# A change to a kernel

A Trainium2 kernel in Tile. Each change is traced through the code before it is run; then its result is given, and at the end why.

## The inputs

From the reference program:

~~~python
D_MODEL = 1024
BATCH = 1
SEQ = 512
DEPTH = 1
CHUNK = 128
MLP_GROUPS = 8
MLP_GROUP_DIM = 128
MLP_WIDTH = MLP_GROUPS * MLP_GROUP_DIM
WINDOW = 128
N_Q_HEADS = 16
N_KV_HEADS = 2
HEAD_DIM = 64
Q_PER_KV = N_Q_HEADS // N_KV_HEADS
ATTN_WIDTH = N_Q_HEADS * HEAD_DIM
KV_WIDTH = N_KV_HEADS * HEAD_DIM
N_BRANCHES = 2
SPLITS = (2 * MLP_WIDTH,
          2 * MLP_WIDTH + ATTN_WIDTH,
          2 * MLP_WIDTH + ATTN_WIDTH + KV_WIDTH,
          2 * MLP_WIDTH + ATTN_WIDTH + 2 * KV_WIDTH)
IN_COLS = 2 * MLP_WIDTH + ATTN_WIDTH + 2 * KV_WIDTH + N_BRANCHES * D_MODEL
PEER_HEADS = 8
PEER_NKEYS = 128
PEER_EXPERTS = PEER_NKEYS * PEER_NKEYS
PEER_TOPK = 16
PEER_QDIM = 256
PEER_HALF = PEER_QDIM // 2
PEER_BLOCK = 128
ALPHA = (2.0 * DEPTH) ** 0.25
BETA = (8.0 * DEPTH) ** -0.25
LN_EPS = 1e-5
N_MOD = 6
kernel_name = 'hybrid_gmlp_swa_peer_block'
_drawn_inputs = setup_inputs
def setup_inputs(seed: int = 0) -> dict:
    key = jax.random.key(seed)
    ks = jax.random.split(key, 24)
    nrm = lambda k, shape, s: jax.random.normal(k, shape, jnp.float32) * s
    L, D = DEPTH, D_MODEL
    return {
        'x': nrm(ks[0], (BATCH, SEQ, D), 1.0),
        'c': nrm(ks[1], (BATCH, D), 1.0),
        'w_ada': nrm(ks[2], (L, D, N_MOD * D), 0.1 * D ** -0.5),
        'b_ada': nrm(ks[3], (L, N_MOD * D), 0.02),
        'w_in': nrm(ks[4], (L, D, IN_COLS), D ** -0.5),
        'lnv_g': 1.0 + nrm(ks[5], (L, MLP_WIDTH), 0.02),
        'lnv_b': nrm(ks[6], (L, MLP_WIDTH), 0.02),
        'w_spatial': nrm(ks[7], (L, MLP_GROUPS, CHUNK, CHUNK), CHUNK ** -0.5),
        'b_spatial': 1.0 + nrm(ks[8], (L, MLP_GROUPS, CHUNK), 0.1),
        'attn_sinks': nrm(ks[9], (L, N_Q_HEADS), 0.5),
        'w_proj_a': nrm(ks[10], (L, MLP_WIDTH, D), BETA * MLP_WIDTH ** -0.5),
        'w_proj_b': nrm(ks[11], (L, ATTN_WIDTH, D), BETA * ATTN_WIDTH ** -0.5),
        'w_out': nrm(ks[12], (L, D, D), BETA * D ** -0.5),
        'ln1_g': 1.0 + nrm(ks[13], (L, D), 0.02),
        'ln1_b': nrm(ks[14], (L, D), 0.02),
        'w_pq': nrm(ks[15], (L, D, PEER_HEADS * PEER_QDIM), D ** -0.5),
        'sub_keys1': nrm(ks[16], (L, PEER_HEADS, PEER_NKEYS, PEER_HALF), PEER_HALF ** -0.5),
        'sub_keys2': nrm(ks[17], (L, PEER_HEADS, PEER_NKEYS, PEER_HALF), PEER_HALF ** -0.5),
        'peer_u': nrm(ks[18], (L, PEER_EXPERTS, D), D ** -0.5),
        'peer_v': nrm(ks[19], (L, PEER_EXPERTS, D), BETA * PEER_HEADS ** -0.5),
        'ln2_g': 1.0 + nrm(ks[20], (L, D), 0.02),
        'ln2_b': nrm(ks[21], (L, D), 0.02),
    }
def setup_inputs(seed=0):
    import zlib
    import numpy as np
    out = dict(_drawn_inputs(seed))
    spreads = {}
    factors = {'b_ada': 3.206,
     'lnv_g': 33.676,
     'lnv_b': 32.658,
     'b_spatial': 4.131,
     'attn_sinks': 152.515,
     'ln2_g': 25.683,
     'ln2_b': 23.953,
     'w_proj_b': 3.41}
    for name, (base, spread) in spreads.items():
        noise = np.random.default_rng([zlib.crc32(name.encode()), seed]).standard_normal(out[name].shape)
        drawn = base * np.exp(spread * noise) if base else spread * noise
        out[name] = __import__('jax').numpy.asarray(drawn.astype(out[name].dtype))
    for name, factor in factors.items():
        out[name] = (out[name] * factor).astype(out[name].dtype)
    return out
~~~

## The kernel

This version passes the check below. Parts that the changes do not touch are left out, as marked.

~~~python
from contextlib import ExitStack
import concourse.bass as bass
import concourse.tile as tile
from concourse import mybir
from concourse._compat import with_exitstack
from concourse.masks import make_identity
F32 = mybir.dt.float32
F32R = mybir.dt.float32r
F16 = mybir.dt.float16
I32 = mybir.dt.int32
U32 = mybir.dt.uint32
AF = mybir.ActivationFunctionType
ALU = mybir.AluOpType
AX = mybir.AxisListType
P = 128
D = 1024
S = 512
NK = D // P
NT = S // P
ALPHA = 2.0 ** 0.25
EPS = 1e-5
NEG = -3.4028234663852886e38
DENSE = 3
SD = DENSE * P
TG = 16
NTAIL = 4
FPOOL = {0: 2, 1: 2, 2: 0, DENSE: 0}
UPUMP = 1.1
GUV = 2.9
GU = 0
NPRE = 2
PLO = 1
QPUMP = 5.5
GPUMP = 5
VDLY = 3
NRES = 21
GR = 1.8
NEV = 8
EXPD = 3
class Split:
    def __init__(self, hi, lo):
        self.hi, self.lo = hi, lo
    def __getitem__(self, idx):
        return Split(self.hi[idx], self.lo[idx])
@with_exitstack
def block_kernel(ctx, tc, I, out):
    nc = tc.nc
    PS = bass.MemoryType.PSUM
    def mm3(ps, pairs):
        n = len(pairs)
        for i, (l, r) in enumerate(pairs):
            nc.tensor.matmul(ps, l.hi, r.hi, start=(i == 0), stop=False)
            nc.tensor.matmul(ps, l.hi, r.lo, start=False, stop=False)
            last = nc.tensor.matmul(ps, l.lo, r.hi, start=False, stop=(i == n - 1))
        return last
    const = ctx.enter_context(tc.tile_pool(name="const", bufs=1, reuse_waits="tile"))
    ident = const.tile([P, P], F32, name="ident")
    make_identity(nc, ident)
    ones = const.tile([P, P], F32, name="ones")
    nc.gpsimd.memset(ones, 1.0)
    eps = const.tile([P, 1], F32, name="eps")
    nc.gpsimd.memset(eps, EPS)
    mod = const.tile([P, 48], F32, name="mod")
    badac = const.tile([P, 48], F32, name="badac")
    nc.scalar.dma_start(badac, I["b_ada"])
    ln1c = const.tile([P, 2, NK], F32, name="ln1c")
    nc.scalar.dma_start(ln1c, I["ln1c"])
    G2c = const.tile([P, NK], F32, name="G2c")
    B2c = const.tile([P, NK], F32, name="B2c")
    dram = ctx.enter_context(tc.tile_pool(name="dram", bufs=1, space=bass.MemoryType.DRAM))
    NCH = P
    Gpad = dram.tile([SD // TG, P * NCH * TG + 1024], F32, name="Gd")
    Gd = Gpad[:, 0:P * NCH * TG].rearrange("g (p i t) -> g p i t", p=P, i=NCH)
    Ad = dram.tile([NCH, P, SD], F32, name="Ad")
    rowsD = dram.tile([4, D], F32, name="rowsD")
    keep = ctx.enter_context(tc.tile_pool(name="keep", bufs=1, reuse_waits="tile"))
    def big(pool, tag, nm, dt=F32R):
        return pool.tile([P, NK, S], dt, name=nm, tag=tag, bufs=1)
    def ln_stats(pool, src, nm):
        st = pool.tile([P, 2, 6], F32, name=f"st{nm}", tag="lnst", bufs=2)
        for hh in range(2):
            nc.vector.bn_stats(st[:, hh, :], src[:, hh * 512:(hh + 1) * 512])
        mv = pool.tile([P, 2], F32, name=f"mv{nm}", tag="lnmv", bufs=2)
        nc.vector.bn_aggr(mv, st)
        rs = pool.tile([P, 1], F32, name=f"rs{nm}", tag="lnrs", bufs=2)
        nc.scalar.activation(rs, mv[:, 1:2], AF.Sqrt, bias=eps)
        nc.vector.reciprocal(rs, rs)
        return mv, rs
    def ln_apply(pool, dst, src, nm):
        mv, rs = ln_stats(pool, src, nm)
        nc.vector.tensor_scalar(dst, src, mv[:, 0:1], rs, op0=ALU.subtract, op1=ALU.mult)
    with ExitStack() as fr:
        fp = fr.enter_context(tc.tile_pool(name="fp", bufs=1, reuse_waits="tile"))
        wp = fr.enter_context(tc.tile_pool(name="wp", bufs=1, reuse_waits="tile"))
        def load_split(src, nm):
            raw = wp.tile([P, NK * P], F32, name=f"raw{nm}", tag="raw", bufs=4)
            nc.sync.dma_start(raw, src)
            hi = wp.tile([P, NK, P], F32R, name=f"whi{nm}", tag="whi", bufs=2)
            lo = wp.tile([P, NK, P], F32R, name=f"wlo{nm}", tag="wlo", bufs=2)
            hf = hi.rearrange("p k c -> p (k c)")
            nc.scalar.activation(hf, raw, AF.Copy)
            nc.vector.tensor_sub(lo.rearrange("p k c -> p (k c)"), raw, hf.bitcast(F32))
            return Split(hi, lo)
        def load_split_wide(src, nm, tags):
            w = Split(big(fp, tags[0], f"wwhi{nm}"), big(fp, tags[1], f"wwlo{nm}"))
            for j in range(4):
                raw = wp.tile([P, 2, 512], F32, name=f"raww{nm}_{j}", tag="raw", bufs=4)
                nc.sync.dma_start(raw, src[:, 2 * j:2 * j + 2, :])
                js = slice(2 * j, 2 * j + 2)
                nc.scalar.activation(w.hi[:, js, :], raw, AF.Copy)
                nc.vector.tensor_sub(w.lo[:, js, :], raw, w.hi[:, js, :].bitcast(F32))
            return w
        cs = wp.tile([P, D], F32, name="cs")
        crow = wp.tile([1, D], F32, name="crow", tag="raw", bufs=4)
        nc.sync.dma_start(crow, I["c"].unsqueeze(0))
        pmm = fr.enter_context(tc.tile_pool(name="pmm", bufs=1, space=PS, reuse_waits="tile"))
        psc = pmm.tile([P, D], F32, name="psc", tag="ss", bufs=1)
# ... lines 118 to 121 left out
        def mod_chunk(j):
            wa = wp.tile([P, D], F32, name=f"wa{j}", tag="raw", bufs=4)
            nc.sync.dma_start(wa, I["w_ada"][j])
            nc.vector.scalar_tensor_tensor(wa, wa, 1.0, cs, op0=ALU.mult, op1=ALU.mult,
                                           accum_out=mod[:, j:j + 1])
        hT = Split(big(keep, "A", "hThi"), big(keep, "B", "hTlo"))
        def bank(tag, bufs, nm):
            return pmm.tile([P, 512], F32, name=nm, tag=tag, bufs=bufs)
        def proj_T(w, act, nm):
            ps = bank("mm", 3, nm)
            mm3(ps, [(w[:, k, :], act[:, k, :]) for k in range(NK)])
            return ps
        wf4 = Split(big(fp, "C", "w4hi"), big(fp, "D", "w4lo"))
        xt = big(fp, "F", "xt", F32)
        raw4 = fp.tile([P, 4, NK, P], F32, name="raw4", tag="G", bufs=1)
        early = []
        def early_w(i, src):
            raw = raw4[:, i]
            nc.sync.dma_start(raw, src.rearrange("p (k c) -> p k c", k=NK))
            w = wf4[:, :, i * P:(i + 1) * P]
            nc.scalar.activation(w.hi, raw, AF.Copy)
            nc.gpsimd.tensor_sub(w.lo, raw, w.hi.bitcast(F32))
            early.append((w, bank("mm", 3, f"pse{i}") if i < 3 else bank("tr", 2, f"pse{i}")))
        def early_w2(j, tag):
            early.append((load_split(I["w_q"][j], f"q{j}"), bank(*tag, f"psq{j}")))
        first = [I["w_k"], I["w_v"], I["w_q"][0], I["w_q"][1]]
        for k in range(NK):
            mod_chunk(k)
            mod_chunk(8 + k)
            if k % 2 == 0:
                nc.sync.dma_start(xt[:, k:k + 2, :], I["xT"][:, k:k + 2, :])
            if k < 4:
                early_w(k, first[k])
            elif k < 6:
                early_w2(k - 2, ("tr", 2) if k == 4 else ("po", 1))
            nc.vector.tensor_add(mod[:, k:k + 1], mod[:, k:k + 1], badac[:, k:k + 1])
            nc.vector.tensor_scalar(mod[:, 8 + k:9 + k], mod[:, 8 + k:9 + k], badac[:, 8 + k:9 + k], 1.0,
                                    op0=ALU.add, op1=ALU.add)
            ht = wp.tile([P, S], F32, name=f"ht{k}", tag="ht", bufs=2)
            nc.scalar.activation(ht, xt[:, k, :], AF.Identity, scale=mod[:, 8 + k:9 + k], bias=mod[:, k:k + 1])
            nc.scalar.activation(hT.hi[:, k, :], ht, AF.Copy)
            nc.vector.tensor_sub(hT.lo[:, k, :], ht, hT.hi[:, k, :].bitcast(F32))
        for k in range(NK):
            for w, ps in early:
                nc.tensor.matmul(ps, w.hi[:, k, :], hT.hi[:, k, :], start=(k == 0), stop=False)
                nc.tensor.matmul(ps, w.hi[:, k, :], hT.lo[:, k, :], start=False, stop=False)
                nc.tensor.matmul(ps, w.lo[:, k, :], hT.hi[:, k, :], start=False, stop=(k == NK - 1))
        att = ExitStack()
        ap_ = att.enter_context(tc.tile_pool(name="att", bufs=1, reuse_waits="tile"))
        kd = [ap_.tile([P, S], F32, name=f"kd{i}") for i in range(2)]
        ps = early[0][1]
        nc.scalar.copy(kd[0][0:64, :], ps[0:64, :])
        nc.scalar.copy(kd[1][64:128, :], ps[64:128, :])
        nc.gpsimd.dma_start(kd[0][64:128, :], kd[0][0:64, :])
        nc.gpsimd.dma_start(kd[1][0:64, :], kd[1][64:128, :])
        vT = ap_.tile([P, S], F32, name="vT", tag="pc", bufs=2)
        nc.scalar.copy(vT, early[1][1])
        qT = big(keep, "E", "qT", F32)
        for j in range(NK):
            ps = early[2 + j][1] if j < 4 else proj_T(load_split(I["w_q"][j], f"q{j}"), hT, f"psq{j}")
            nc.scalar.activation(qT[:, j, :], ps, AF.Copy, scale=0.125)
        vn = ap_.tile([P, NT, P], F32, name="vn")
        ps = bank("tr", 2, "psvn")
# ... lines 185 to 187 left out
        mcur = ap_.tile([P, P], F32, name="mcur")
        nc.gpsimd.affine_select(mcur, ones, pattern=[[-1, P]], compare_op=ALU.is_ge, fill=0.0, base=0,
                                channel_multiplier=1)
        mcurT = ap_.tile([P, P], F32, name="mcurT")
        nc.gpsimd.affine_select(mcurT, ones, pattern=[[1, P]], compare_op=ALU.is_ge, fill=0.0, base=0,
                                channel_multiplier=-1)
        mcur_i = ap_.tile([P, 4, P], I32, name="mcur_i")
        for j in range(4):
            nc.vector.tensor_copy(mcur_i[:, j, :], mcur)
        sink = ap_.tile([P, 16], F32, name="sink")
        nc.scalar.dma_start(sink, I["sinks"].partition_broadcast(P))
        oT = Split(big(fp, "C", "oThi"), big(fp, "D", "oTlo"))
        def attn_group(n, gh):
            nm = f"{n}_{gh}"
            kv = gh // 2
            sm = ap_.tile([P, 4, P], F32, name=f"sm{nm}", tag="sm", bufs=2)
            pss = pmm.tile([P, 4, 256], F32, name=f"pss{nm}", tag="ss", bufs=1)
            for i in range(4):
                h = 4 * gh + 2 * (i % 2) + i // 2
                r0 = 64 * (h % 2)
                lq = qT[r0:r0 + 64, h // 2, n * P:(n + 1) * P]
                if n > 0:
                    nc.tensor.matmul(pss[:, i, :], lq, kd[kv][r0:r0 + 64, (n - 1) * P:(n + 1) * P],
                                     start=True, stop=True)
                else:
                    nc.tensor.matmul(pss[:, i, P:], lq, kd[kv][r0:r0 + 64, 0:P], start=True, stop=True)
            if n > 0:
                nc.scalar.copy(sm, pss[:, :, 0:P])
            else:
                nc.gpsimd.memset(sm, NEG)
            nc.vector.copy_predicated(sm, mcur_i, pss[:, :, P:])
            st = ap_.tile([P, 4, 4], F32, name=f"ast{nm}", tag="ast", bufs=2)
            m, nm_, z, es = (st[:, i, :] for i in range(4))
            sk = sink[:, 4 * gh:4 * gh + 4]
            nc.vector.tensor_reduce(m, sm, AX.X, ALU.max)
            nc.vector.tensor_max(m, m, sk)
            nc.vector.tensor_scalar(nm_, m, -1.0, None, op0=ALU.mult)
            nc.vector.tensor_sub(es, sk, m)
            nc.scalar.activation(es, es, AF.Exp)
            for i in range(4):
                nc.scalar.activation(sm[:, i, :], sm[:, i, :], AF.Exp, bias=nm_[:, i:i + 1],
                                     accum_out=z[:, i:i + 1])
            nc.vector.tensor_add(z, z, es)
            nc.vector.reciprocal(z, z)
            nc.vector.tensor_mul(sm, sm, z.unsqueeze(2).to_broadcast([P, 4, P]))
            pt = bank("tr", 2, f"pt{nm}")
            for i in range(4):
                nc.tensor.transpose(pt[:, i * P:(i + 1) * P], sm[:, i, :], ident)
            ptv = pt.rearrange("p (h q) -> p h q", h=4)
            pc = ap_.tile([P, 4, P], F32, name=f"pc{nm}", tag="pc", bufs=2)
            nc.vector.tensor_mul(pc, ptv, mcurT.unsqueeze(1).to_broadcast([P, 4, P]))
            po = bank("po", 1, f"po{nm}")
            vs = slice(kv * 64, kv * 64 + 64)
            if n > 0:
                pp = ap_.tile([P, 4, P], F32, name=f"pp{nm}", tag="pp", bufs=2)
                nc.vector.tensor_sub(pp, ptv, pc)
            for par in range(2):
                o = po[par * 64:par * 64 + 64, 0:256].rearrange("p (a q) -> p a q", a=2)
                nc.tensor.matmul(o, vn[:, n, vs], pc[:, 2 * par:2 * par + 2, :], start=True, stop=(n == 0))
                if n > 0:
                    nc.tensor.matmul(o, vn[:, n - 1, vs], pp[:, 2 * par:2 * par + 2, :], start=False, stop=True)
            pv = po[:, 0:256].rearrange("p (a q) -> p a q", a=2)
            dst = (slice(None), slice(2 * gh, 2 * gh + 2), slice(n * P, (n + 1) * P))
            nc.scalar.copy(oT.hi[dst], pv)
            nc.vector.tensor_sub(oT.lo[dst], pv, oT.hi[dst].bitcast(F32))
        vln = fp.tile([P, NT, D], F32, name="vln", tag="F", bufs=1)
        w = None
        for n in range(NT):
            for gh in range(4):
                attn_group(n, gh)
                u = 4 * n + gh
                if u % 8 == 0:
                    w = load_split_wide(I["w_gv"][u // 8], f"gv{u // 8}", ("G", "H"))
                if u % 2 == 1:
                    t = (u % 8) // 2
                    ps = bank("mm", 3, f"psgv{u}")
                    mm3(ps, [(hT[:, k, t * P:(t + 1) * P], w[:, k, :]) for k in range(NK)])
                    nc.scalar.activation(vln[:, t, (u // 8) * 512:(u // 8) * 512 + 512], ps, AF.Gelu)
        att.close()
        sp_ = ExitStack()
        sp = sp_.enter_context(tc.tile_pool(name="sp", bufs=1, reuse_waits="tile"))
        lnv = sp.tile([P, 2, D], F32, name="lnv")
        nc.sync.dma_start(lnv, I["lnv"].partition_broadcast(P))
        bsr = sp.tile([P, 8, P], F32, name="bsr")
        nc.sync.dma_start(bsr, I["b_sp"].partition_broadcast(P))
        wst = sp.tile([P, 8, P], F32, name="wst")
        nc.sync.dma_start(wst, I["w_sp"])
        nc.gpsimd.affine_select(wst, wst, pattern=[[0, 8], [1, P]], compare_op=ALU.is_ge, fill=0.0, base=0,
                                channel_multiplier=-1)
        uT = big(keep, "E", "uT", F32)
        for j in range(NK):
            ps = proj_T(load_split(I["w_u"][j], f"u{j}"), hT, f"psu{j}")
            nc.scalar.activation(uT[:, j, :], ps, AF.Gelu)
            if j % 2 == 0:
                t = j // 2
                ln_apply(sp, vln[:, t, :], vln[:, t, :], f"v{t}")
                nc.vector.tensor_mul(vln[:, t, :], vln[:, t, :], lnv[:, 0, :])
                nc.vector.tensor_add(vln[:, t, :], vln[:, t, :], lnv[:, 1, :])
        aT = Split(big(fp, "G", "aThi"), big(fp, "H", "aTlo"))
        for g in range(8):
# ... lines 288 to 291 left out
            mx = sp.tile([P, NT, P], F32, name=f"mx{g}", tag="mx", bufs=2)
            nc.vector.tensor_add(mx, ps.rearrange("p (c t) -> p c t", c=NT),
                                 bsr[:, g, :].unsqueeze(1).to_broadcast([P, NT, P]))
            mf = mx.rearrange("p c t -> p (c t)")
            nc.vector.tensor_mul(mf, mf, uT[:, g, :])
            nc.scalar.activation(aT.hi[:, g, :], mf, AF.Copy)
            nc.vector.tensor_sub(aT.lo[:, g, :], mf, aT.hi[:, g, :].bitcast(F32))
        sp_.close()
        gp = fr.enter_context(tc.tile_pool(name="gp", bufs=1, reuse_waits="tile"))
        part = big(keep, "E", "part", F32)
        for j in range(NK):
            ps = proj_T(load_split(I["w_gate"][8 + j], f"gb{j}"), hT, f"psgb{j}")
            gt = gp.tile([P, S], F32, name=f"gb{j}", tag="g", bufs=2)
            nc.scalar.activation(gt, ps, AF.Sigmoid)
            for i in range(16 + 4 * j, 20 + 4 * j):
# ... lines 307 to 309 left out
        nc.vector.tensor_add(mod[:, 16:48], mod[:, 16:48], badac[:, 16:48])
        nc.vector.tensor_scalar(mod[:, 16:24], mod[:, 16:24], 1.0, None, op0=ALU.add)
        nc.vector.tensor_scalar(mod[:, 32:48], mod[:, 32:48], 1.0, None, op0=ALU.add)
        nc.vector.tensor_mul(G2c, ln1c[:, 0, :], mod[:, 32:40])
        nc.vector.tensor_mul(B2c, ln1c[:, 1, :], mod[:, 32:40])
        nc.vector.tensor_add(B2c, B2c, mod[:, 24:32])
        mT = Split(fp.tile([P, NK, S], F32R, name="mThi", tag="F", bufs=1),
                   gp.tile([P, NK, S], F32R, name="mTlo"))
        m4 = gp.tile([P, 4, NK], F32, name="m4")
        for i, src in enumerate((mod[:, 16:24], mod[:, 40:48], G2c, B2c)):
            nc.vector.tensor_copy(m4[:, i, :], src)
        pst = bank("tr", 2, "pst")
        nc.tensor.transpose(pst[0:32, 0:P], m4.rearrange("p a k -> p (a k)"), ident)
        m4t = gp.tile([32, P], F32, name="m4t")
        nc.scalar.copy(m4t, pst[0:32, 0:P])
        nc.sync.dma_start(rowsD.rearrange("a (k c) -> (a k) c", k=NK), m4t)
        gt1r = gp.tile([P, D], F32, name="gt1r")
        nc.sync.dma_start(gt1r, rowsD[0].partition_broadcast(P))
        wo = [None, None]
        for j in range(NK):
            if j == 4:
                wo[0] = load_split_wide(I["w_out"][0], "wo0", ("C", "D"))
            ps = proj_T(load_split(I["w_gate"][j], f"ga{j}"), hT, f"psga{j}")
            gt = gp.tile([P, S], F32, name=f"ga{j}", tag="g", bufs=2)
            nc.scalar.activation(gt, ps, AF.Sigmoid)
            ps = proj_T(load_split(I["w_pa"][j], f"pa{j}"), aT, f"pspa{j}")
            mt = gp.tile([P, S], F32, name=f"mt{j}", tag="mt", bufs=2)
            nc.vector.tensor_mul(mt, ps, gt)
            nc.vector.tensor_add(mt, mt, part[:, j, :])
            nc.scalar.activation(mT.hi[:, j, :], mt, AF.Copy)
            nc.vector.tensor_sub(mT.lo[:, j, :], mt, mT.hi[:, j, :].bitcast(F32))
        wo[1] = load_split_wide(I["w_out"][1], "wo1", ("G", "H"))
        xhat = keep.tile([P, NT, D], F32, name="xhat", tag="E", bufs=1)
        h2T = Split(big(keep, "A", "h2Thi"), big(keep, "B", "h2Tlo"))
        def early_U(i):
            w = load_split(I["uT"][i], f"U{i}")
            ps = pmm.tile([P, D], F32, name=f"psU{i}", tag="ss", bufs=1)[:, 0:SD]
            mm3(ps, [(w[:, k, :], h2T[:, k, 0:SD]) for k in range(NK)])
            a = gp.tile([P, S], F32, name=f"act{i}", tag="mt", bufs=2)[:, 0:SD]
            nc.scalar.activation(a, ps, AF.Gelu)
            nc.sync.dma_start(Ad[i], a)
        for hh in range(2):
            for t in range(NT):
                ps = bank("mm", 3, f"pso{hh}{t}")
                mm3(ps, [(mT[:, k, t * P:(t + 1) * P], wo[hh][:, k, :]) for k in range(NK)])
                if hh == 1 and t == NT - 1:
                    for i in range(NPRE):
                        early_U(i)
                z = xhat[:, t, hh * 512:(hh + 1) * 512]
                xr = gp.tile([P, 512], F32, name=f"xr{hh}{t}", tag="xr", bufs=2)
                nc.sync.dma_start(xr, I["x"][t * P:(t + 1) * P, hh * 512:(hh + 1) * 512])
                nc.vector.tensor_mul(z, ps, gt1r[:, hh * 512:(hh + 1) * 512])
                nc.vector.scalar_tensor_tensor(z, xr, ALPHA, z, op0=ALU.mult, op1=ALU.add)
# ... lines 363 to 365 left out
                for kh in range(2):
                    pt = bank("tr", 2, f"ptx{t}{kh}")
                    hf = gp.tile([P, 4, P], F32, name=f"hf{t}{kh}", tag="hf", bufs=2)
# ... lines 369 to 371 left out
                    for k4 in range(4):
                        k = 4 * kh + k4
                        if k < NEV:
                            nc.scalar.activation(hf[:, k4, :], pt[:, k4 * P:(k4 + 1) * P], AF.Identity,
                                                 scale=G2c[:, k:k + 1], bias=B2c[:, k:k + 1])
                        else:
                            nc.vector.tensor_scalar(hf[:, k4, :], pt[:, k4 * P:(k4 + 1) * P], G2c[:, k:k + 1],
                                                    B2c[:, k:k + 1], op0=ALU.mult, op1=ALU.add)
                    dst = (slice(None), slice(4 * kh, 4 * kh + 4), slice(t * P, (t + 1) * P))
                    nc.scalar.activation(h2T.hi[dst], hf, AF.Copy)
                    nc.vector.tensor_sub(h2T.lo[dst], hf, h2T.hi[dst].bitcast(F32))
    pw = ctx.enter_context(tc.tile_pool(name="pw", bufs=1, reuse_waits="tile"))
    actp = ctx.enter_context(tc.tile_pool(name="actp", bufs=1, reuse_waits="tile"))
    gat = ctx.enter_context(tc.tile_pool(name="gat", bufs=1, reuse_waits="tile"))
    pu = ctx.enter_context(tc.tile_pool(name="pu", bufs=1, space=PS, reuse_waits="tile"))
    last = {}
    def behind(ins, other):
        tc.add_manual_dep(ins.ins, other.ins.name,
                          mybir.DependencyInfo(mybir.DependencyClass.NoSync, mybir.DependencyReason.DATA))
    def paced(ins):
        behind(ins, last["dve"])
    def load_split2(src, nm, pool=None):
        raw = pw.tile([P, NK * P], F32, name=f"raw{nm}", tag="raw", bufs=4)
        last["dma"] = nc.sync.dma_start(raw, src)
        hi = (pool or pw).tile([P, NK * P], F32R, name=f"hi{nm}", tag="hi", bufs=1 if pool else 3)
        lo = (pool or pw).tile([P, NK * P], F32R, name=f"lo{nm}", tag="lo", bufs=1 if pool else 3)
        h = nc.scalar.activation(hi, raw, AF.Copy)
        if "expn" in last:
            last["expn"] -= 1
            if last["expn"] == 0:
                behind(last["exp"], h)
        if last.get("pool"):
            last["pool_lo"] = nc.gpsimd.tensor_sub(lo, raw, hi.bitcast(F32))
        else:
            last["dve"] = nc.vector.tensor_sub(lo, raw, hi.bitcast(F32))
        return Split(hi, lo)
    i1s = gat.tile([P, NT, P], F32, name="i1s")
    i2s = gat.tile([P, NT, P], F32, name="i2s")
    gs = gat.tile([P, NT, P], F32, name="gs")
    scs = gat.tile([P, NT, P], F32, name="scs")
    bg = []
    credit = [0.0]
    def pump(us):
        credit[0] += us
        while credit[0] > 0 and bg:
            try:
                credit[0] -= next(bg[0])
            except StopIteration:
                bg.pop(0)
    def raw_row(nm):
        return pw.tile([P, D], F32, name=nm, tag="raw", bufs=4)
    h2n = gat.tile([P, D], F32, name="h2n", tag="facc0", bufs=1)
    def rows_x1():
        g2r, b2r = raw_row("g2r"), raw_row("b2r")
        nc.sync.dma_start(g2r, rowsD[2].partition_broadcast(P))
        nc.sync.dma_start(b2r, rowsD[3].partition_broadcast(P))
        nc.vector.tensor_mul(h2n, xhat[:, DENSE, :], g2r)
        nc.vector.tensor_add(h2n, h2n, b2r)
        yield 2.4
        g1, b1 = raw_row("g1"), raw_row("b1")
        nc.sync.dma_start(g1, I["ln1r"][0].partition_broadcast(P))
        nc.sync.dma_start(b1, I["ln1r"][1].partition_broadcast(P))
        for t in range(NT):
            nc.vector.tensor_mul(xhat[:, t, :], xhat[:, t, :], g1)
            nc.vector.tensor_add(xhat[:, t, :], xhat[:, t, :], b1)
            yield 2.4
    tk = ExitStack()
    tp = tk.enter_context(tc.tile_pool(name="tp", bufs=1, reuse_waits="tile"))
    pq = tk.enter_context(tc.tile_pool(name="pq", bufs=1, space=PS, reuse_waits="tile"))
    sall = tp.tile([P, 16, NT, P], F32, name="sall")
    subk = tp.tile([P, 2, 8, P], F32, name="subk")
    nc.sync.dma_start(subk, I["subk"])
    io16i = tp.tile([P, 16], I32, name="io16i")
    nc.gpsimd.iota(io16i, pattern=[[1, 16]], base=0, channel_multiplier=0)
    io16 = tp.tile([P, 16, P], F16, name="io16")
    nc.vector.tensor_copy(io16, io16i.unsqueeze(2).to_broadcast([P, 16, P]))
    ioi = tp.tile([P, P], I32, name="ioi")
    nc.gpsimd.iota(ioi, pattern=[[1, P]], base=0, channel_multiplier=0)
    io = gat.tile([P, P, 2], F16, name="io")
    nc.vector.tensor_copy(io, ioi.unsqueeze(2).to_broadcast([P, P, 2]))
    def query(h, half):
        nm = f"{h}_{half}"
        w = load_split2(I["w_pq"][2 * h + half], f"pq{nm}")
        ps = pu.tile([P, S], F32, name=f"psq{nm}", tag="mm", bufs=2)
        wv = Split(w.hi.rearrange("p (k c) -> p k c", k=NK), w.lo.rearrange("p (k c) -> p k c", k=NK))
        mm3(ps, [(wv[:, k, :], h2T[:, k, :]) for k in range(NK)])
        qt = tp.tile([P, S], F32, name=f"qt{nm}", tag="qt", bufs=2)
        nc.scalar.copy(qt, ps)
        return qt
    def scores(h, half, qt):
        pss = pq.tile([P, NT, P], F32, name=f"pssc{h}_{half}", tag="s", bufs=2)
        for t in range(NT):
            nc.tensor.matmul(pss[:, t, :], qt[:, t * P:(t + 1) * P], subk[:, half, h, :], start=True, stop=True)
        nc.scalar.copy(sall[:, 2 * h + half, :, :], pss)
    def top16(vals, idx, src, n, nm):
        nc.vector.max(vals[:, 0:8], src)
        nc.vector.max_index(idx[:, 0:8], vals[:, 0:8], src)
        rest_ = tp.tile([P, n], F32, name=f"rst{nm}", tag=f"rst{n}", bufs=2)
        nc.vector.match_replace(rest_, vals[:, 0:8], src, NEG)
        nc.vector.max(vals[:, 8:16], rest_)
        nc.vector.max_index(idx[:, 8:16], vals[:, 8:16], rest_)
    def topk(nm, n, src, dst):
        def tl(what, shape, dt):
            return tp.tile(shape, dt, name=f"{what}{nm}", tag=f"{what}_{n}", bufs=2 if n == DENSE else 1)
# ... lines 476 to 499 left out
        for i, to in ((0, i1s), (1, i2s)):
# ... lines 501 to 514 left out
    def softmax():
        lanes = NT * 8
        s3, g3 = (a.rearrange("p t (h k) -> p (t h) k", k=16) for a in (scs, gs))
        nc.vector.tensor_tensor(g3, s3, s3[:, :, 0:1].to_broadcast([P, lanes, 16]), op=ALU.subtract)
        last["exp"] = nc.scalar.activation(gs, gs, AF.Exp)
        last["expn"] = EXPD
        z = tp.tile([P, lanes], F32, name="z")
        nc.vector.tensor_reduce(z, g3, AX.X, ALU.add)
        nc.vector.reciprocal(z, z)
        nc.vector.tensor_mul(g3, g3, z.unsqueeze(2).to_broadcast([P, lanes, 16]))
        yield 1.9
    def topk_head(h):
        return topk(f"h{h}_", DENSE, lambda half, j: sall[:, 2 * h + half, j, :],
                    lambda a: a[:, 0:DENSE, 16 * h:16 * h + 16])
    def topk_last():
        return topk("l_", 8, lambda half, j: sall[:, 2 * j + half, DENSE, :],
                    lambda a: a[:, DENSE, :].rearrange("p (h k) -> p h k", h=8))
    def spread():
        gb = ExitStack()
        gpool = gb.enter_context(tc.tile_pool(name="gpool", bufs=1, reuse_waits="tile"))
        pg = gb.enter_context(tc.tile_pool(name="pg", bufs=1, space=PS, reuse_waits="tile"))
        shp = [P, TG // 2, P, 2]
        for t in range(DENSE):
            pt = pg.tile([P, 3, P], F32, name=f"ptg{t}", tag="ptg", bufs=1)
            for i, src in enumerate((i1s, i2s, gs)):
                nc.tensor.transpose(pt[:, i, :], src[:, t, :], ident)
            iT = gpool.tile([P, 2, P], F16, name=f"iT{t}", tag="iT", bufs=2)
            nc.scalar.copy(iT, pt[:, 0:2, :])
            gT = gpool.tile([P, 2, P], F16, name=f"gT{t}", tag="gT", bufs=2)
# ... lines 544 to 547 left out
            for q in range(P // TG):
                nm = f"{t}_{q}"
                def tok(a, n=TG):
                    return (a[:, q * TG:q * TG + n].rearrange("p (a b) -> p a b", b=2).unsqueeze(2)
                            .to_broadcast([P, n // 2, P, 2]))
                oh = [gpool.tile(shp, F16, name=f"oh{i}_{nm}", tag=f"oh{i}", bufs=2) for i in range(3)]
# ... lines 554 to 560 left out
                stg = gpool.tile([P, NCH, TG], F32, name=f"stg{nm}", tag="stg", bufs=2)
                for b in range(TG // 4):
                    ps = pg.tile([P, 4, P], F32, name=f"psg{nm}_{b}", tag="psg", bufs=5)
# ... lines 564 to 568 left out
                    nc.scalar.activation(stg[:, :, 4 * b:4 * b + 4], ps.rearrange("p t i -> p i t"), AF.Copy,
                                         scale=1.0 / 32768.0)
                c0, n = res["first"], len(res["ids"])
                sl = slice(t * P + q * TG, t * P + (q + 1) * TG)
                if n:
                    nc.vector.tensor_mul(res["tile"][:, 0:n, sl], res["tile"][:, 0:n, sl], stg[:, c0:c0 + n, :])
                if n < NRES:
                    nc.vector.tensor_copy(res["tile"][:, n:NRES, sl], stg[:, c0 + n:c0 + NRES, :])
                res["spread"] = sl.stop
                for lo, hi in ((0, c0), (c0 + NRES, NCH)):
                    nc.sync.dma_start(Gd[t * (P // TG) + q][:, lo:hi, :], stg[:, lo:hi, :])
                yield 0.5
        gb.close()
    wg = gat.tile([P, P], F32, name="wg")
    def gather():
        idx = gat.tile([P, P], I32, name="idx")
        nc.vector.scalar_tensor_tensor(idx, i1s[:, DENSE, :], 128.0, i2s[:, DENSE, :], op0=ALU.mult, op1=ALU.add)
        for s in range(P):
            rows = gat.tile([P, D], F32, name=f"ru{s}", tag="rows", bufs=4)
            d = nc.gpsimd.indirect_dma_start(out=rows, out_offset=None, in_=I["peer_u"],
                                             in_offset=bass.IndirectOffsetOnAxis(ap=idx[:, s:s + 1], axis=0))
            if s < 8:
                behind(d, last["pool_lo"])
            paced(nc.vector.scalar_tensor_tensor(rows, rows, 1.0, h2n, op0=ALU.mult, op1=ALU.mult,
                                                 accum_out=wg[:, s:s + 1]))
            yield 1.2
        facc = [gat.tile([P, D], F32, name=f"facc{i}", tag=f"facc{i}", bufs=1) for i in range(2)]
        nc.scalar.activation(wg, wg, AF.Gelu)
        nc.vector.tensor_mul(wg, wg, gs[:, DENSE, :])
        yield 0.2
        for s in range(P):
            rows = gat.tile([P, D], F32, name=f"rv{s}", tag="rows", bufs=4)
            nc.gpsimd.indirect_dma_start(out=rows, out_offset=None, in_=I["peer_v"],
                                         in_offset=bass.IndirectOffsetOnAxis(ap=idx[:, s:s + 1], axis=0))
            fa = facc[s % 2]
            if s < 2:
                nc.vector.tensor_scalar(fa, rows, wg[:, s:s + 1], None, op0=ALU.mult)
            else:
                paced(nc.vector.scalar_tensor_tensor(fa, rows, wg[:, s:s + 1], fa, op0=ALU.mult, op1=ALU.add))
            yield 1.2
        nc.vector.tensor_add(facc[0], facc[0], facc[1])
        yield 1.2
        finish(DENSE, [facc[0][:, 0:512], facc[0][:, 512:1024]])
        yield 10
    def U_resident(i):
        w = load_split2(I["uT"][i], f"U{i}")
        ps = pu.tile([P, SD], F32, name=f"psU{i}", tag="mm", bufs=2)
        wv = Split(w.hi.rearrange("p (k c) -> p k c", k=NK), w.lo.rearrange("p (k c) -> p k c", k=NK))
        last["U"] = mm3(ps, [(wv[:, k, :], h2T[:, k, 0:SD]) for k in range(NK)])
        slot, n = res["tile"][:, len(res["ids"]), :], res["spread"]
        if n < SD:
            nc.scalar.activation(slot[:, n:], ps[:, n:], AF.Gelu)
        if n:
            a = actp.tile([P, SD], F32, name=f"act{i}", tag="act", bufs=4)
            nc.scalar.activation(a[:, 0:n], ps[:, 0:n], AF.Gelu)
            nc.vector.tensor_mul(slot[:, 0:n], slot[:, 0:n], a[:, 0:n])
        res["ids"].append(i)
    def U_chunk(i, keep_act):
        w = load_split2(I["uT"][i], f"U{i}")
        ps = pu.tile([P, SD], F32, name=f"psU{i}", tag="mm", bufs=2)
        wv = Split(w.hi.rearrange("p (k c) -> p k c", k=NK), w.lo.rearrange("p (k c) -> p k c", k=NK))
        last["U"] = mm3(ps, [(wv[:, k, :], h2T[:, k, 0:SD]) for k in range(NK)])
        a = actp.tile([P, SD], F32, name=f"act{i}", tag="act", bufs=4)
        nc.scalar.activation(a, ps, AF.Gelu)
        if not keep_act:
            nc.sync.dma_start(Ad[i], a)
        return a
    def finish(t, halves):
        vp, rows = vs["lp"], vs["rows"]
        z = xhat[:, t, :]
        tmp = vp.tile([P, D], F32, name=f"fin{t}", tag="fin", bufs=1)
        for hh in range(2):
            hs = slice(hh * 512, (hh + 1) * 512)
            nc.vector.tensor_mul(tmp[:, hs], halves[hh], rows[0][:, hs])
            nc.vector.scalar_tensor_tensor(z[:, hs], z[:, hs], ALPHA, tmp[:, hs], op0=ALU.mult, op1=ALU.add)
        mv, rs = ln_stats(vp, z, f"o{t}")
        if FPOOL[t]:
            nmu = vp.tile([P, 1], F32, name=f"nmu{t}", tag="nmu", bufs=2)
            nc.scalar.activation(nmu, mv[:, 0:1], AF.Copy, scale=-1.0)
        for hh in range(2):
            hs = slice(hh * 512, (hh + 1) * 512)
            if hh < 2 - FPOOL[t]:
                nc.vector.scalar_tensor_tensor(z[:, hs], z[:, hs], mv[:, 0:1], rows[1][:, hs], op0=ALU.subtract,
                                               op1=ALU.mult)
                nc.vector.scalar_tensor_tensor(z[:, hs], z[:, hs], rs, rows[2][:, hs], op0=ALU.mult, op1=ALU.add)
            else:
                nc.scalar.activation(z[:, hs], z[:, hs], AF.Identity, bias=nmu)
                nc.gpsimd.tensor_mul(z[:, hs], z[:, hs], rows[1][:, hs])
                nc.scalar.activation(z[:, hs], z[:, hs], AF.Copy, scale=rs)
                nc.gpsimd.tensor_add(z[:, hs], z[:, hs], rows[2][:, hs])
            nc.sync.dma_start(out[t * P:(t + 1) * P, hs], z[:, hs])
    vs = {}
    def open_v():
        vp = ctx.enter_context(tc.tile_pool(name="vp", bufs=1, reuse_waits="tile"))
        pa = ctx.enter_context(tc.tile_pool(name="pa", bufs=1, space=PS, reuse_waits="tile"))
        vs["vp"] = vp
        vs["acc"] = [[pa.tile([P, 512], F32, name=f"acc{t}{n}") for n in range(2)] for t in range(DENSE)]
    def open_late():
        lp = ctx.enter_context(tc.tile_pool(name="lp", bufs=1, side="right", reuse_waits="tile"))
        vs["lp"] = lp
        vs["rows"] = [lp.tile([P, D], F32, name=f"fr{i}") for i in range(3)]
        nc.sync.dma_start(vs["rows"][0], rowsD[1].partition_broadcast(P))
        for i in range(2):
            nc.sync.dma_start(vs["rows"][1 + i], I["ln2r"][i].partition_broadcast(P))
    gcur = {}
    def load_G(run):
        g = vs["vp"].tile([P, SD // TG, 8, TG], F32, name=f"G{run[0]}", tag="G", bufs=2)
        for lo, hi in ((0, 16), (16, 22), (22, 24)) if not gcur else ((0, 24),):
            nc.sync.dma_start(g[:, lo:hi, 0:len(run), :],
                              Gd[lo:hi, :, run[0]:run[-1] + 1, :].rearrange("g p i t -> p g i t"))
        for j, i in enumerate(run):
            gcur[i] = g[:, :, j, :]
    def V_chunk(i, a, n_done, weighted=False):
        vp = vs["vp"]
        w = load_split2(I["peer_v"][i * P:(i + 1) * P, :], f"V{i}", vs["lp"] if n_done == NCH - NTAIL else None)
        if weighted:
            wf = a
        else:
            wf = vp.tile([P, SD], F32, name=f"wf{i}", tag="wf", bufs=2)
            nc.vector.tensor_mul(wf.rearrange("p (g t) -> p g t", t=TG), a.rearrange("p (g t) -> p g t", t=TG),
                                 gcur[i])
        wsp = Split(vp.tile([P, SD], F32R, name=f"wh{i}", tag="wh", bufs=NTAIL),
                    vp.tile([P, SD], F32R, name=f"wl{i}", tag="wl", bufs=NTAIL))
        nc.scalar.activation(wsp.hi, wf, AF.Copy)
        nc.vector.tensor_sub(wsp.lo, wf, wsp.hi.bitcast(F32))
        if n_done >= NCH - NTAIL:
            tail.append((wsp, w))
            return
        for t in range(DENSE):
            for n in range(2):
                V_products(t, n, wsp, w, n_done == 0, False)
    tail = []
    def V_products(t, n, wsp, w, st, sp_):
        l = wsp[:, t * P:(t + 1) * P]
        r = w[:, n * 512:(n + 1) * 512]
        acc = vs["acc"][t][n]
        m = nc.tensor.matmul(acc, l.hi, r.hi, start=st, stop=False)
        if st:
            behind(m, last["U"])
        nc.tensor.matmul(acc, l.hi, r.lo, start=False, stop=False)
        nc.tensor.matmul(acc, l.lo, r.hi, start=False, stop=sp_)
    last["pool"] = PLO > 0
    qt = query(0, 0)
    for j in range(16):
        nxt = query((j + 1) // 2, (j + 1) % 2) if j < 15 else U_chunk(NPRE, False)
        scores(j // 2, j % 2, qt)
        qt = nxt
        if j % 2 == 1:
            bg.append(topk_head(j // 2))
        pump(QPUMP)
    done = []
    res = {}
    cur = [NPRE]
    def end_topk():
        tk.close()
        last["pool"] = PLO > 1
        res["stack"] = ExitStack()
        rp = res["stack"].enter_context(tc.tile_pool(name="rp", bufs=1, side="right", reuse_waits="tile"))
        res["tile"] = rp.tile([P, NRES, SD], F32, name="res")
        res["ids"] = []
        res["first"] = cur[0] + 1
        res["spread"] = 0
        return
        yield
    def end_spread():
        done.append(1)
        last["pool"] = False
        return
        yield
    bg += [topk_last(), softmax(), end_topk(), spread(), end_spread(), rows_x1()]
    gt = gather()
    n_g = 0
    spilled = list(range(NPRE + 1))
    n_v = 0
    def pump_gather(n):
        nonlocal n_g
        for _ in range(int(n_g + n) - int(n_g)):
            next(gt, None)
        n_g += n
    def runs(ids):
        out_ = []
        for i in ids:
            if out_ and len(out_[-1]) < 8 and out_[-1][-1] == i - 1:
                out_[-1].append(i)
            else:
                out_.append([i])
        return out_
    i = NPRE + 1
    while not done or len(res["ids"]) < NRES:
        cur[0] = i
        if res and len(res["ids"]) < NRES:
            U_resident(i)
            pump(GPUMP)
        else:
            U_chunk(i, False)
            spilled.append(i)
            pump(GPUMP if res else UPUMP + 1.2 * bool(last.get("pool")))
        i += 1
    open_v()
    for _ in range(VDLY):
        U_chunk(i, False)
        spilled.append(i)
        pump(2.7)
        i += 1
    uvruns = runs(range(i, NCH))
    for n, j in enumerate(res["ids"]):
        if n in (3, 10):
            load_G(uvruns[n // 10])
        V_chunk(j, res["tile"][:, n, :], n_v, True)
        n_v += 1
        pump(2)
        pump_gather(GR)
    res["stack"].close()
    open_late()
    pend = None
    for n, run in enumerate(uvruns):
        if n > 1:
            load_G(run)
        for j in run:
            a = U_chunk(j, True)
            if pend is not None:
                V_chunk(*pend, n_v)
                n_v += 1
            pend = (j, a)
            pump(2)
            pump_gather(GUV)
    V_chunk(*pend, n_v)
    n_v += 1
    left = 260 - n_g
    for run in runs(spilled):
        load_G(run)
        for j in run:
            if (j - run[0]) % 4 == 0:
                n = min(4, run[-1] + 1 - j)
                ar = vs["lp"].tile([P, 4, SD], F32, name=f"ar{j}", tag="ar", bufs=2)
                d = nc.sync.dma_start(ar[:, 0:n, :], Ad[j:j + n].rearrange("i p t -> p i t"))
                behind(d, last["dma"])
            V_chunk(j, ar[:, (j - run[0]) % 4, :], n_v)
            n_v += 1
            pump_gather(left / (len(spilled) - 6))
    pump(1e9)
    pump_gather(300)
# ... lines 811 to 819 left out
    def colchunks(w, n):
        return c(w.reshape(8, 128, n, 128).transpose(2, 1, 0, 3).reshape(n, 128, 1024))
    def wide(w, n):
        return c(w.reshape(8, 128, n, 512).transpose(2, 1, 0, 3))
    def col(v):
        return v.reshape(-1, 128).T
# ... lines 826 to 855 left out
def kernel(**inputs):
# ... lines 857 to 861 left out
    for name, a in _layouts(inputs).items():
        arrays[f"in_{name}_dram"] = a
        args[name] = nc.dram_tensor(f"in_{name}_dram", a.shape, mybir.dt.from_np(a.dtype),
                                    kind="ExternalInput").ap()
    out = nc.dram_tensor("out_0_dram", (S, D), F32, kind="ExternalOutput").ap()
# ... lines 867 to 871 left out
~~~

## The check

Each version is built for the chip and then run in the instruction-level simulator with its race detector on. The run must end, and the outputs must be finite and agree with the reference within bounds. A version can fail by a data race, a semaphore race, a deadlock, NaN or inf, wrong values, a read of memory that it has not written, or a refusal by the build. The simulator fills memory that was never written with NaN and refuses most reads of bytes that still belong to an earlier tile. Tile gives a tile its slot at its first write; tiles of one tag take their slots in the order in which the code first writes them, while other ready work may be reordered; a deadlock over slots is found when the kernel is built.

## Change 1, to the kernel above

~~~diff
--- before.py
+++ after.py
@@ -34,6 +34,7 @@
 GPUMP = 5
 VDLY = 3
 NRES = 21
+NPS = 28
 GR = 1.8
 NEV = 8
 EXPD = 3
@@ -73,6 +74,7 @@
     Gd = Gpad[:, 0:P * NCH * TG].rearrange("g (p i t) -> g p i t", p=P, i=NCH)
     Ad = dram.tile([NCH, P, SD], F32, name="Ad")
     rowsD = dram.tile([4, D], F32, name="rowsD")
+    LoD = dram.tile([NPS, P, D], F32R, name="LoD")
     keep = ctx.enter_context(tc.tile_pool(name="keep", bufs=1, reuse_waits="tile"))
     def big(pool, tag, nm, dt=F32R):
         return pool.tile([P, NK, S], dt, name=nm, tag=tag, bufs=1)
@@ -166,6 +168,24 @@
                 nc.tensor.matmul(ps, w.hi[:, k, :], hT.hi[:, k, :], start=(k == 0), stop=False)
                 nc.tensor.matmul(ps, w.hi[:, k, :], hT.lo[:, k, :], start=False, stop=False)
                 nc.tensor.matmul(ps, w.lo[:, k, :], hT.hi[:, k, :], start=False, stop=(k == NK - 1))
+        pre_ = ExitStack()
+        pre = pre_.enter_context(tc.tile_pool(name="pre", bufs=1, reuse_waits="tile"))
+        def presplit():
+            raws = {}
+            def load(k):
+                raws[k] = pre.tile([P, D], F32, name=f"praw{k}", tag="praw", bufs=2)
+                nc.gpsimd.dma_start(raws[k], I["uT"][NCH - NPS + k])
+            load(0)
+            for k in range(NPS):
+                if k + 1 < NPS:
+                    load(k + 1)
+                yield
+                hi = pre.tile([P, D], F32R, name=f"phi{k}", tag="phi", bufs=1)
+                lo = pre.tile([P, D], F32R, name=f"plo{k}", tag="plo", bufs=1)
+                nc.scalar.activation(hi, raws[k], AF.Copy)
+                nc.vector.tensor_sub(lo, raws[k], hi.bitcast(F32))
+                nc.gpsimd.dma_start(LoD[k], lo)
+        ps_steps = presplit()
         att = ExitStack()
         ap_ = att.enter_context(tc.tile_pool(name="att", bufs=1, reuse_waits="tile"))
         kd = [ap_.tile([P, S], F32, name=f"kd{i}") for i in range(2)]
@@ -256,6 +276,8 @@
             for gh in range(4):
                 attn_group(n, gh)
                 u = 4 * n + gh
+                for _ in range(2 if u % 4 == 3 else 1):
+                    next(ps_steps, None)
                 if u % 8 == 0:
                     w = load_split_wide(I["w_gv"][u // 8], f"gv{u // 8}", ("G", "H"))
                 if u % 2 == 1:
@@ -277,6 +299,7 @@
         uT = big(keep, "E", "uT", F32)
         for j in range(NK):
             ps = proj_T(load_split(I["w_u"][j], f"u{j}"), hT, f"psu{j}")
+            next(ps_steps, None)
             nc.scalar.activation(uT[:, j, :], ps, AF.Gelu)
             if j % 2 == 0:
                 t = j // 2
@@ -296,7 +319,10 @@
             nc.vector.tensor_mul(mf, mf, uT[:, g, :])
             nc.scalar.activation(aT.hi[:, g, :], mf, AF.Copy)
             nc.vector.tensor_sub(aT.lo[:, g, :], mf, aT.hi[:, g, :].bitcast(F32))
+        for _ in ps_steps:
+            pass
         sp_.close()
+        pre_.close()
         gp = fr.enter_context(tc.tile_pool(name="gp", bufs=1, reuse_waits="tile"))
         part = big(keep, "E", "part", F32)
         for j in range(NK):
@@ -390,7 +416,7 @@
                           mybir.DependencyInfo(mybir.DependencyClass.NoSync, mybir.DependencyReason.DATA))
     def paced(ins):
         behind(ins, last["dve"])
-    def load_split2(src, nm, pool=None):
+    def load_split2(src, nm, pool=None, low=None):
         raw = pw.tile([P, NK * P], F32, name=f"raw{nm}", tag="raw", bufs=4)
         last["dma"] = nc.sync.dma_start(raw, src)
         hi = (pool or pw).tile([P, NK * P], F32R, name=f"hi{nm}", tag="hi", bufs=1 if pool else 3)
@@ -400,7 +426,9 @@
             last["expn"] -= 1
             if last["expn"] == 0:
                 behind(last["exp"], h)
-        if last.get("pool"):
+        if low is not None:
+            nc.sync.dma_start(lo, low)
+        elif last.get("pool"):
             last["pool_lo"] = nc.gpsimd.tensor_sub(lo, raw, hi.bitcast(F32))
         else:
             last["dve"] = nc.vector.tensor_sub(lo, raw, hi.bitcast(F32))
@@ -611,7 +639,7 @@
         finish(DENSE, [facc[0][:, 0:512], facc[0][:, 512:1024]])
         yield 10
     def U_resident(i):
-        w = load_split2(I["uT"][i], f"U{i}")
+        w = load_split2(I["uT"][i], f"U{i}", low=LoD[i - NCH + NPS] if i >= NCH - NPS else None)
         ps = pu.tile([P, SD], F32, name=f"psU{i}", tag="mm", bufs=2)
         wv = Split(w.hi.rearrange("p (k c) -> p k c", k=NK), w.lo.rearrange("p (k c) -> p k c", k=NK))
         last["U"] = mm3(ps, [(wv[:, k, :], h2T[:, k, 0:SD]) for k in range(NK)])
@@ -624,7 +652,7 @@
             nc.vector.tensor_mul(slot[:, 0:n], slot[:, 0:n], a[:, 0:n])
         res["ids"].append(i)
     def U_chunk(i, keep_act):
-        w = load_split2(I["uT"][i], f"U{i}")
+        w = load_split2(I["uT"][i], f"U{i}", low=LoD[i - NCH + NPS] if i >= NCH - NPS else None)
         ps = pu.tile([P, SD], F32, name=f"psU{i}", tag="mm", bufs=2)
         wv = Split(w.hi.rearrange("p (k c) -> p k c", k=NK), w.lo.rearrange("p (k c) -> p k c", k=NK))
         last["U"] = mm3(ps, [(wv[:, k, :], h2T[:, k, 0:SD]) for k in range(NK)])
@@ -718,7 +746,6 @@
         pump(QPUMP)
     done = []
     res = {}
-    cur = [NPRE]
     def end_topk():
         tk.close()
         last["pool"] = PLO > 1
@@ -726,7 +753,7 @@
         rp = res["stack"].enter_context(tc.tile_pool(name="rp", bufs=1, side="right", reuse_waits="tile"))
         res["tile"] = rp.tile([P, NRES, SD], F32, name="res")
         res["ids"] = []
-        res["first"] = cur[0] + 1
+        res["first"] = NCH - NPS
         res["spread"] = 0
         return
         yield
@@ -753,9 +780,9 @@
             else:
                 out_.append([i])
         return out_
-    i = NPRE + 1
+    todo, ready = list(range(NPRE + 1, NCH - NPS)), list(range(NCH - NPS, NCH))
     while not done or len(res["ids"]) < NRES:
-        cur[0] = i
+        i = (ready if res and ready else todo).pop(0)
         if res and len(res["ids"]) < NRES:
             U_resident(i)
             pump(GPUMP)
@@ -763,14 +790,14 @@
             U_chunk(i, False)
             spilled.append(i)
             pump(GPUMP if res else UPUMP + 1.2 * bool(last.get("pool")))
-        i += 1
     open_v()
     for _ in range(VDLY):
+        i = (ready or todo).pop(0)
         U_chunk(i, False)
         spilled.append(i)
         pump(2.7)
-        i += 1
-    uvruns = runs(range(i, NCH))
+    todo += ready
+    uvruns = runs(todo)
     for n, j in enumerate(res["ids"]):
         if n in (3, 10):
             load_G(uvruns[n // 10])
@@ -795,7 +822,7 @@
     V_chunk(*pend, n_v)
     n_v += 1
     left = 260 - n_g
-    for run in runs(spilled):
+    for run in runs(sorted(spilled)):
         load_G(run)
         for j in run:
             if (j - run[0]) % 4 == 0:
~~~

### Trace

1. Hunks in order.
 - `NPS = 28` and DRAM tile `LoD` `[28, P, 1024]`, dtype F32R.
 - New pool `pre`: tag `praw` (2 slots), `phi` (1), `plo` (1), each 4 KiB per partition. Generator `presplit` loads `I["uT"][100+k]` on the gpsimd queue, splits it, and stores `lo` to `LoD[k]` on gpsimd.
 - `next(ps_steps)` calls in the attention and `w_u` loops, a drain loop, then `pre_.close()`.
 - `load_split2` gains `low`: `nc.sync.dma_start(lo, low)` replaces the subtraction for chunks 100..127, called from `U_resident` and `U_chunk`.
 - `cur` is removed. `res["first"]` becomes 100. `todo`/`ready` lists replace the counter `i`, and `uvruns` and the spilled runs come from lists.
 PSUM is untouched.

2. How many steps run? Attention: 16 groups, with an extra step at `u % 4 == 3`, so 20 `next` calls. The first call does load(0), load(1) and stops, so 19 chunks are split (k=0..18). The `w_u` loop makes 8 calls, k=19..26. `for _ in ps_steps` finishes k=27, where `if k + 1 < NPS` skips the load. All 28 rows of `LoD` are written before any reader.

3. Can `praw` slots deadlock? With 2 slots, at step k the live tiles are k and k+1. load(k+2) comes after `nc.vector.tensor_sub(lo, raws[k], ...)` in the code, so the slot of k is released by work already issued. On the gpsimd queue, the store of `lo` k comes before that load and needs only the subtraction of k. For `plo` with one slot, the subtraction of k+1 needs that store to finish, and the store needs nothing later. There is no cycle.

4. Pool nesting: `pre` opens, then `att` opens and closes, `sp` opens and closes, and then `pre_.close()` precedes the opening of `gp`. This is last-in first-out.

5. Space during attention, in bytes per partition, eps counted as 32: const 1568; keep A, B, E 49152; fp C, D, F, G, H 81920; wp raw 16384 + whi 8192 + wlo 8192 + cs 4096 + ht 4096 = 40960; subtotal 173600. `pre`: 8192 + 4096 + 4096 = 16384, giving 189984. att: kd 4096, pc 4096, vn 2048, mcur 512, mcurT 512, mcur_i 2048, sink 64, sm 4096, ast 128, pp 4096 = 21696. Total 211680, against about 208 KiB = 212992 usable. Roughly 1 KiB remains. The `gp` phase of the passing kernel already adds to about 211.3 thousand by the same count. The sum fits on the printed lines. The later phases gain no SBUF tile.

6. Engine operands in the split: `nc.scalar.activation(hi, raws[k], AF.Copy)` writes F32R from F32, and the subtraction reads `hi.bitcast(F32)`, both in SBUF. This is the same form as `load_split`.

7. The DMAs touching F32R deserve their own check. `nc.gpsimd.dma_start(LoD[k], lo)`: source F32R, destination F32R. The Trainium skill's page "DMA: Bandwidth & Descriptors" states that a float32r source is read as float32, so a float32r destination always casts, and that a casting DMA is for SWDGE (GpSimd) only. The store is issued from gpsimd, so the cast is permitted there.

8. Now the reader: `hi = (pool or pw).tile([P, NK * P], F32R, ...)` and likewise `lo` are F32R. The new line is `nc.sync.dma_start(lo, low)`, with `low = LoD[i - NCH + NPS]`, also F32R. Do the matching dtypes save it? By the same rule they do not: the source counts as float32 while the destination is float32r, which is a cast. The queue is sync, which is HWDGE, and the page says this split is enforced at build time, not merely advised. No `bitcast(F32)` stands on either side.

9. Does the passing kernel already contain such a DMA on sync? Its printed loads land in F32 tiles, `raw`, `raww`, `wa`, `xt`, `raw4`, `lnv`, `bsr`, `wst`, `G`, `ar` and `fr` among them. Each F32R tile in the printed code (`hi`, `lo`, `hT`, `wf4`, `oT`, `aT`, `mT`, `h2T`, `wh`, `wl` among them) is filled by a compute engine. The new line is therefore the first HWDGE DMA into float32r that is visible, and no earlier line shows the builder accepting one.

10. Is the line reached? `ready` is `range(100, 128)`. Once `end_topk` fills `res`, `i = (ready if res and ready else todo).pop(0)` gives 100, and `U_resident(100)` passes `low=LoD[0]`. The `while` condition requires 21 residents, so it is certain during tracing.

11. The list logic: `res["first"] = 100`, and residents take 100..120 in order because `ready` pops from the front and every pop goes to `U_resident` until 21 are held. `spread` writes `Gd` for (0,100) and (121,128), and resident weights go through `stg[:, c0:c0 + n]` and `stg[:, c0 + n:c0 + NRES]`. Later `ready` chunks go to `spilled`, read through `runs(sorted(spilled))`. `todo += ready` keeps what remains, ascending. Spilled chunks 121 and up have their `Gd` columns. Parts of `spread` are left out; the printed indices agree. Removing `cur` leaves no printed reader of it.

12. Removed subtractions: for chunks 100..127 `last["pool_lo"]` and `last["dve"]` are not refreshed. Both were set earlier, by `query` with `last["pool"]` true and by later `V_chunk` loads with no `low`. The `LoD` write before its read is ordered because `LoD` is a tile whose accesses Tile tracks.

13. Weighing: counts, slots, nesting, space and list order hold on the printed lines. The one fault is `nc.sync.dma_start(lo, low)`, a casting DMA into float32r from a hardware-descriptor queue. It is met at build, before any simulated run, on every schedule. The forecast is a refusal by the build; the residual doubt is whether this builder treats float32r to float32r as a plain copy.

Verdict before the run: the build refuses it (chance of passing: 10 in 100).

### Result

The version was refused by the build.

~~~text
ValueError: only gpsimd can initiate dmas that cast (dtypes that differ, or float32r to float32r), but attempted to cast in_=AP(tensor=Tile(name='LoD_79', shape=VecI64([28, 128, 1024]), dtype=dt.float32r, base_partition=0, manual_sbuf_range=None, manual_base_name=None, donated_from=None), offset=0, ap=[[1024, 128], [1, 1024]], const_val=None, runtime_checks=(), dep_tracking_offset=None) to out=AP(tensor=Tile(name='loU100_6213', shape=VecI64([128, 1024]), dtype=dt.float32r, base_partition=0, manual_sbuf_range=None, manual_base_name=None, donated_from=None), offset=0, ap=[[1024, 128], [1, 1024]], const_val=None, runtime_checks=(), dep_tracking_offset=None)
  line 895, in kernel: block_kernel(tc, args, out)
  line 787, in block_kernel: U_resident(i)
  line 642, in U_resident: w = load_split2(I["uT"][i], f"U{i}", low=LoD[i - NCH + NPS] if i >= NCH - NPS else None)
  line 430, in load_split2: nc.sync.dma_start(lo, low)
~~~

## Trying a fix

Step 8 of the trace found this fault. The message names `LoD_79`, [28, 128, 1024], and `loU100_6213`, both float32r, at `nc.sync.dma_start(lo, low)` for chunk 100. The repair must issue this read from gpsimd; the `LoD[k]` store already is, and no other printed DMA has this slip.

~~~diff
--- before.py
+++ after.py
@@ -428,5 +428,5 @@
                 behind(last["exp"], h)
         if low is not None:
-            nc.sync.dma_start(lo, low)
+            nc.gpsimd.dma_start(lo, low)
         elif last.get("pool"):
             last["pool_lo"] = nc.gpsimd.tensor_sub(lo, raw, hi.bitcast(F32))
~~~

The refusal names gpsimd as the one queue that may cast, and `lo` keeps its float32r type on every write, so the matmul operands stay as they were. No tile or slot is added. The loads now share the Pool queue with the gathers; for their data they need a free `lo` slot and a finished `LoD` row. The remaining risk is the tight margin of roughly 1 KiB during attention, which the refusal hid, and left-out lines of `spread`. Chance of passing: 72 in 100.

The patched version passed the check.

The pass confirms that the read of `LoD` from gpsimd is accepted and that the outputs agree in the simulator; the patched version was not run on a chip. The patch cures the fault: the casting read goes to the queue that may cast. It gives up the sync queue for these reads, whose descriptors Pool now generates. The try's "must issue this read from gpsimd" is too strict: by the message's wording, a read whose two sides are both viewed as float32 is no cast. The attention space total passed, untested alone.

## Why change 1 failed

The queue that issues a casting DMA decides the case. The rule is in the message and on the Trainium skill's DMA page: a float32r destination always casts, even from a float32r source, and casting belongs to GpSimd.

Before the change, a compute engine filled `lo`: `nc.gpsimd.tensor_sub` or `nc.vector.tensor_sub` wrote it in SBUF, and no printed DMA had a float32r destination.

On a chip. The build refuses this version, so no program exists and nothing reaches a chip.

The trace in hindsight. Step 8 decided it, using the cast rule set out in step 7, and step 10 correctly picked chunk 100 and `LoD[0]`. The message settles the doubt left in step 13 about float32r to float32r. The patched version keeps the gpsimd store of step 7 and the same pools and lists, so its pass supports that store, steps 2 to 4, the attention total of step 5, and step 11. The sentence of step 5 that the later phases gain no SBUF tile is false: `pre` stays open until after `sp_.close()`, so the `sp` phase also carries its 16384 bytes per partition. Step 11 touched left-out lines and said so.

To carry over. When a change stages a float32r tile through DRAM, check each DMA's issuing engine: a float32r destination counts as a cast even from a float32r source, so either issue that DMA from gpsimd, as the patch does, or make it a plain float32 to float32 copy.
